# A change to a kernel

A Trainium2 kernel in raw Bass. Each change is traced through the code before it is run; then its result is given, and at the end why.

## The inputs

From the reference program:

~~~python
D_MODEL = 1024
BATCH = 1
SEQ = 256
DEPTH = 1
MOBA_HEAD_DIM = 64
MOBA_HEADS = (D_MODEL // 2) // MOBA_HEAD_DIM
MOBA_WIDTH = MOBA_HEADS * MOBA_HEAD_DIM
MOBA_BLOCK = 256
MOBA_TOPK = 3
Q_BLOCK = 128
GLA_HEADS = 4
GLA_VAL_DIM = (D_MODEL // 2) // GLA_HEADS
GLA_KEY_DIM = GLA_VAL_DIM // 2
GLA_VWIDTH = GLA_HEADS * GLA_VAL_DIM
GLA_KWIDTH = GLA_HEADS * GLA_KEY_DIM
GLA_GATE_RANK = 16
GLA_GATE_TAU = 16.0
GLA_CHUNK = 64
MIX_WIDTH = MOBA_WIDTH + GLA_VWIDTH
IN_COLS = 3 * MOBA_WIDTH + 2 * GLA_KWIDTH + 2 * GLA_VWIDTH + GLA_GATE_RANK
D_FF = 256 * ((8 * D_MODEL // 3 + 255) // 256)
CONV_WIDTH = 3
ROPE_THETA = 10000.0
EPS = 1e-6
CHUNK = 64
D_FF_2 = 2816
FFN_RES_WEIGHT = 0.5
ADA_SUBLAYERS = 3
ADA_WIDTH = ADA_SUBLAYERS * 3 * D_MODEL
MLA_HEADS = 8
MLA_Q_RANK = 256
MLA_KV_RANK = 128
MLA_NOPE = 64
MLA_ROPE = 32
MLA_V = 64
CA_HEADS = 8
CA_HEAD_DIM = 64
CA_LEFT_CHUNKS = 8
CA_BAND = CA_LEFT_CHUNKS + 1
MAX_REL_DIST = 256
CA_WIDTH = CA_HEADS * CA_HEAD_DIM
def setup_inputs(seed=0):
    out = dict(first_inputs(seed))
    for name, value in second_inputs(seed + 1).items():
        if name != "x":
            out[name + "_2"] = value
    return out
def setup_inputs(seed=0):
    import zlib
    import numpy as np
    out = dict(_drawn_inputs(seed))
    spreads = {}
    factors = {'attn_norm_g': 2.708,
     'b_gate': 3.076,
     'gla_norm_g': 6.217,
     'ffn_norm_g': 3.948,
     'conv_b': 3.994,
     'final_norm_g': 2.769,
     'mla_q_norm_2': 8.0,
     'mla_kv_norm_2': 3.218,
     'rel_bias_2': 4.312,
     'ffn2_norm_2': 3.782}
    for name, (base, spread) in spreads.items():
        noise = np.random.default_rng([zlib.crc32(name.encode()), seed]).standard_normal(out[name].shape)
        drawn = base * np.exp(spread * noise) if base else spread * noise
        out[name] = __import__('jax').numpy.asarray(drawn.astype(out[name].dtype))
    for name, factor in factors.items():
        out[name] = (out[name] * factor).astype(out[name].dtype)
    return out
~~~

## The kernel

This version passes the check below. Parts that the changes do not touch are left out, as marked.

~~~python
from contextlib import ExitStack
import numpy as np
import concourse.bass as bass
from concourse import mybir
P = 128
D = 1024
S = 256
KC = D // P
DFF = 2816
FT = DFF // P
HALF = 1024
NSLOT = 4
# ... lines 13 to 18 stand in the diff
GROUPS = [NEXT, NEXT, TILES, PAIRS, TILES, PAIRS, TILES, PAIRS]
RAW = 4
SW = S + 2
# ... lines 22 to 26 left out
C_OUT1 = C_IN1 + 12
# ... lines 28 to 59 left out
def build(nc, w, ada_w, x_in, cols_in, tab_in, gmask_in, glr_in, gup_in, bias_in, c_in, pos_in, out):
# ... lines 61 to 67 left out
    with ExitStack() as ctx:
        sb = lambda name, shape, dt=F32: ctx.enter_context(nc.sbuf_tensor(name, shape, dt))
        sem = lambda name: ctx.enter_context(nc.semaphore(name))
        raw = sb("raw", [P, NSLOT, HALF])
        w_hi = sb("w_hi", [P, NSLOT, HALF], F32R)
        w_lo = sb("w_lo", [P, NSLOT, HALF], F32R)
        X = sb("X", [P, KC, S])
        xn = sb("xn", [P, KC, S])
# ... lines 76 to 82 stand in the diff
        sd = sb("sd", [P, 2, S])
        epsc = sb("epsc", [P, 3])
        cols = sb("cols", [P, NCOL])
        tab = sb("tab", [P, NTAB])
        mean = sb("mean", [P, 3, P])
        ident = sb("ident", [P, P])
        mod = sb("mod", [P, 3, 24])
        modA = sb("modA", [P, 3, KC])
        cos2 = sb("cos2", [P, S])
# ... lines 92 to 107 left out
        ffn = phase([("act_hi", [P, FT, S], F32R), ("act_lo", [P, FT, S], F32R), ("cv", [P, 2, 2, SW], F32),
                     ("sg", [P, 2, S], F32), ("av", [P, 2, S], F32), ("raw_line", [P, 120], F32),
                     ("xr_h", [P, KC, XW], F32R), ("xr_l", [P, KC, XW], F32R), ("under_lat", [P, 256], F32),
                     ("gain_sq", [P, 3, S], F32), ("under_b2", [P, 3328], F32), ("ada_raw", [P, 4, HALF], F32), ("cact", [P, HALF], F32)])
        act_hi, act_lo, cv, sg, av, _, xr_h, xr_l, _, gain_sq, _, ada_raw, cact = ffn.values()
        b1 = phase([("qT", [P, 4, S], F32), ("kT", [P, 4, S], F32), ("mv", [P, 2, 512], F32),
                    ("gv", [P, 2, 512], F32), ("gq", [P, 2, S], F32), ("gk", [P, 2, S], F32),
                    ("gr", [P, 4, S], F32), ("G", [P, 2, S], F32), ("E", [P, 2, 2, S], F32),
                    ("QL", [P, 2, 2, S], F32), ("KL", [P, 2, 2, S], F32), ("AT0", [P, 4, S], F32),
                    ("AT1", [P, 4, P], F32), ("og", [P, 4, S], F32), ("qraw", [P, 2, 2 * S], F32),
                    ("rt", [P, 2, 2 * S], F32), ("glr", [P, S], F32), ("w_glr", [P, 128], F32),
# ... lines 119 to 125 stand in the diff
                    ("cak", [P, 4, S], F32), ("cav", [P, 2, 512], F32), ("l_sd", [P, 2, S], F32), ("kpr", [P, S], F32), ("qpr", [P, 2 * S], F32),
                    ("rt2", [P, 2 * S], F32), ("yh2", [P, 8, S], F32R), ("yl2", [P, 8, S], F32R),
                    ("sm2", [P, 2, 768], F32), ("pt2", [P, 2, 768], F32), ("st2", [P, 2, 3, 4], F32), ("line2", [P, 104], F32),
                    ("bm", [P, 8, S], F32), ("th", [P, 16, S], F32)],
                   early=[("lat", [P, 3, S], F32), ("latsq", [P, 3, S], F32), ("cqh", [P, 3, S], F32R), ("cql", [P, 3, S], F32R)])
        ps = ctx.enter_context(nc.psum_tensor("ps", [P, 8, 512], F32))
        x_landed = [sem(f"x_landed{i}") for i in range(4)]
        cols_landed, tab_landed, aux_landed, bias_landed = map(sem, ("cols_landed", "tab_landed", "aux_landed", "bias_landed"))
        pos_landed, gmask_landed = sem("pos_landed"), sem("gmask_landed")
        raw_landed = [sem(f"raw_landed{i}") for i in range(NSLOT)]
# ... lines 136 to 142 stand in the diff
        own_act, own_dve, own_pool = sem("own_act"), sem("own_dve"), sem("own_pool")
        cv_base, cv_gate, cv_own, av_done, sg_done, ah_done, act_ready, down_full = map(
            sem, ("cv_base", "cv_gate", "cv_own", "av_done", "sg_done", "ah_done", "act_ready", "down_full"))
        ones_ready, xg_done, raw_read = sem("ones_ready"), sem("xg_done"), sem("raw_read")
        c_landed, cact_ready, ada_used, mod_ready, gsq_done, sq_sum, gain_sum = map(
            sem, ("c_landed", "cact_ready", "ada_used", "mod_ready", "gsq_done", "sq_sum", "gain_sum"))
        trig_red, trig_done = sem("trig_red"), sem("trig_done")
        glr_done, glr_sb, gup_done, z_done, ls_done = map(sem, ("glr_done", "glr_sb", "gup_done", "z_done", "ls_done"))
        rot_done, rope_done = map(sem, ("rot_done", "rope_done"))
        lv_d, lv_e, lv_q, lv_k, lv_full, lv_copied = map(sem, ("lv_d", "lv_e", "lv_q", "lv_k", "lv_full", "lv_copied"))
        go_full, go_sq, go_ss, go_sd, go_rstd, go_spread, gr_silu, go_v, yg_hi, yg_ready = map(
            sem, ("go_full", "go_sq", "go_ss", "go_sd", "go_rstd", "go_spread", "gr_silu", "go_v", "yg_hi", "yg_ready"))
        at_s, at_m, at_e, at_n, at_t, at_p0, at_p1, at_o, at_yh, at_y = map(
            sem, ("at_s", "at_m", "at_e", "at_n", "at_t", "at_p0", "at_p1", "at_o", "at_yh", "at_y"))
        lat_sq, lat_ss, lat_sd, lat_v, lat_hi, lat_ready2, uq_full = map(
            sem, ("lat_sq", "lat_ss", "lat_sd", "lat_v", "lat_hi", "lat_ready2", "uq_full"))
        pe_rot, pe_done, br_used, br_done, mh_ready, ml_ready, bm_ready = map(
            sem, ("pe_rot", "pe_done", "br_used", "br_done", "mh_ready", "ml_ready", "bm_ready"))
        out_written = sem("out_written")
# ... lines 162 to 164 left out
        def col(name, j=0):
            return cols[:, COL[name] + j:COL[name] + j + 1]
        def over(ap, n):
            return ap.unsqueeze(1).to_broadcast([ap.shape[0], n, ap.shape[1]])
        def slot(h):
            return h % NSLOT
        xg = ada_raw[:, 0:2, :].rearrange("p a (b n) -> p (a b) n", n=S)
        def pair(a, p):
            return a[:, 2 * p:2 * p + 2, :]
        def tiles(a, k):
            return a[:, k[0]:k[0] + k[1], :]
        def later(a, l):
            if l >= LEVELS:
                return a
            if len(a.shape) == 2:
                return a.rearrange("p (m two q) -> p m two q", two=2, q=1 << l)[:, :, 1, :]
            return a.rearrange("p h (m two q) -> p h m two q", two=2, q=1 << l)[:, :, :, 1, :]
        def mix_out(o):
            return ps[:, 4 + o // 2, (o % 2) * S:(o % 2) * S + S]
        def ffn_out(o):
            return ps[:, 4 + o % 4, 0:S]
        def splits(m):
            return sum(len(g) for g in GROUPS[:m])
        def scaled(m):
            return sum(len(g) for g in GROUPS[:m] if g is not TILES)
        class Own:
            def __init__(self, eng, s):
                self.eng, self.s, self.n = eng, s, 0
            def mark(self, ins):
                ins.then_inc(self.s, 1)
                self.n += 1
            def wait(self):
                self.eng.wait_ge(self.s, self.n)
# ... lines 198 to 207 left out
        def _(sp):
            def load(h, k):
                sp.dma_start(raw[:, k, :], w[h, :, :] if isinstance(h, int) else w[ds(h, 1), :, :].rearrange("a p n -> (a p) n")).then_inc(raw_landed[k], 16)
            for p in range(4):
                sp.dma_start(pair(X, p), x_in[:, 2 * p:2 * p + 2, :]).then_inc(x_landed[p], 16)
# ... lines 213 to 221 left out
            for p in range(4):
                sp.wait_ge(resid_done, 5 * KC + 1 + p)
                sp.dma_start(out[:, 2 * p:2 * p + 2, :], pair(X, p)).then_inc(out_written, 16)
            sp.wait_ge(out_written, 64)
        @block.gpsimd
        def _(pool):
            own = Own(pool, own_pool)
            for j, n in enumerate((D, 256, 128)):
                ins = pool.memset(mean[:, j, :], 1.0 / n)
            ins.then_inc(mean_ready, 1)
            pool.memset(epsc[:, 0:1], EPS)
            pool.memset(epsc[:, 1:2], EPS * EPS)
            pool.memset(rstd_w[:, S:SW], 1.0).then_inc(ones_ready, 1)
            own.mark(pool.memset(ident[:, :], 0.0))
            own.wait()
            pool.affine_select(out=ident[:, :], in_=ident[:, :], compare_op=ALU.not_equal, fill=1.0, base=0,
                               pattern=[[-1, P]], channel_multiplier=1).then_inc(consts_ready, 1)
# ... lines 239 to 249 stand in the diff
                    evacuated(pool, 1)
                if l >= 2:
                    pool.wait_ge(lv_full, 2 * (l - 1))
                pool.tensor_tensor(b1["KL"][:, l % 2, :, :], b1["gk"][:, :, :], b1["E"][:, l % 2, :, :], ALU.mult).then_inc(lv_k, 1)
# ... lines 254 to 257 left out
            sums = {"plain": 0, "gain": 0}
            def add_squares(q, k, n=1):
                pool.wait_ge(sq_done, KC * q + k + n)
                if sums["plain"]:
                    pool.wait_ge(sq_sum, sums["plain"])
                pool.tensor_tensor(xn[:, 0:n, :], xn[:, 0:n, :], xn[:, k:k + n, :], ALU.add).then_inc(sq_sum, 1)
                sums["plain"] += 1
            def add_gain_squares(k):
                pool.wait_ge(gsq_done, k + 1)
                if sums["gain"]:
                    pool.wait_ge(gain_sum, sums["gain"])
                pool.tensor_tensor(gain_sq[:, 0, :], gain_sq[:, 0, :], gain_sq[:, 1 + k % 2, :], ALU.add).then_inc(gain_sum, 1)
# ... lines 270 to 272 left out
            pool.wait_ge(half_used, 2 * (C_OUT1 + 4))
            pool.dma_start(cact[:, :], c_in.to_broadcast([P, HALF])).then_inc(c_landed, 16)
# ... lines 275 to 291 left out
            for h in range(8):
                ins = pool.tensor_tensor(b2["bm"][:, h, :], b2["bm"][:, h, :], table("chunked", S), ALU.add)
# ... lines 294 to 303 left out
        def _(pe):
            def three(o, lh, ll, rh, rl, start, stop):
                pe.matmul(o, lh, rh, start=start, stop=False, skip_group_check=True)
                pe.matmul(o, lh, rl, start=False, stop=False, skip_group_check=True)
                return pe.matmul(o, ll, rh, start=False, stop=stop, skip_group_check=True)
            def keep_clock(bank, n):
                for _ in range(n):
                    pe.matmul(ps[:, bank, 0:3 * P], mean[:, 0, :], mean[:, :, :].rearrange("p a n -> p (a n)"), start=True, stop=True)
            def feature_tile(c, h, kc, first, last, shifted=False):
# ... lines 313 to 315 left out
                for f in range(2):
                    wc = slice((kc % 4) * 256 + f * P, (kc % 4) * 256 + f * P + P)
                    o = ps[:, raw_bank(c) + f, 0:n] if shifted else ps[:, u % 2, f * S:f * S + S]
                    m = three(o, w_hi[:, slot(h), wc], w_lo[:, slot(h), wc], vh[:, kc, 0:n], vl[:, kc, 0:n],
                              first and (shifted or f == 0), last)
                return m
            def first_two(c, m_x, between=None, sums=None, sums_at=2, shifted=False):
                u, h = bank_use(c), 2 * c
                starts = [k0 for k0, _ in GROUPS[m_x]]
                x_wait = splits(m_x)
                if c:
# ... lines 327 to 333 stand in the diff
                        pe.wait_ge(xl_ready, x_wait + 1 + starts.index(kc))
                    for j in range(2):
                        m = feature_tile(c + j, h + j, kc, kc == 0, False, shifted)
                        if kc == 3:
                            m.then_inc(half_used, 1)
# ... lines 339 to 342 left out
                for j in range(2):
# ... lines 344 to 348 left out
                    m.then_inc(half_used, 1)
            def chunk(c, i=0, tokens_out=False, halves=(0, 1), shifted=False, m_x=None):
                ah, al = xh, xl
# ... lines 352 to 355 left out
                for half in halves:
                    h = 2 * c + half
                    pe.wait_ge(lo_ready, h + 1 + 4 * i)
                    for k in range(4):
                        kc = 4 * half + k
                        first, last = half == 0 and k == 0, half == 1 and k == 3
                        if m_x and kc % 2 == 0:
                            pe.wait_ge(xl_ready, splits(m_x) + kc // 2 + 1)
                        if not tokens_out:
                            m = feature_tile(c, h, kc, first, last, shifted)
                            continue
                        for f in range(2):
# ... lines 368 to 370 left out
                            pe.matmul(o, ah[:, kc, a], w_hi[:, slot(h), wcol], start=first and f == 0, stop=False, skip_group_check=True)
                            pe.matmul(o, al[:, kc, a], w_hi[:, slot(h), wcol], start=False, stop=False, skip_group_check=True)
                            m = pe.matmul(o, ah[:, kc, a], w_lo[:, slot(h), wcol], start=False, stop=last, skip_group_check=True)
# ... lines 374 to 385 stand in the diff
                    pe.wait_ge(sq_done, KC * q + KC)
                for j, k in enumerate(tiles_left):
                    m = ones(ps[:, bank, 0:S], xn[:, k, :], j == 0, j == len(tiles_left) - 1)
                m.then_inc(ss_done, 1)
            def att_s(g, q, kt, pe_q=None, pe_k=None):
# ... lines 391 to 395 left out
                for o, qs, n in blocks:
                    for hh in range(2):
                        row = slice(64 * hh, 64 * hh + 64)
                        m = pe.matmul(ps[:, a + hh, o:o + n], q[row, t4, qs:qs + P], kt[row, t4, 0:n], start=o == 0, stop=pe_q is None and o > 0,
                                      skip_group_check=True)
                if pe_q is not None:
                    for o, qs, n in blocks:
                        for hh in range(2):
                            h = 2 * t4 + hh
                            row = slice(32 * (h % 4), 32 * (h % 4) + 32)
                            m = pe.matmul(ps[:, a + hh, o:o + n], pe_q[row, h // 4, qs:qs + P], pe_k[row, 0:n], start=False, stop=o > 0,
                                          skip_group_check=True)
# ... lines 408 to 433 left out
            def level(l):
# ... lines 435 to 444 left out
                for i, (ks, qs) in enumerate([(lo_, hi_)] if l == LEVELS else [(lo_, lo_), (hi_, hi_)]):
                    for ht in range(2):
                        for par in range(2):
                            o = ht * S + i * w
                            m = pe.matmul(ps[:, 2 + par, o:o + w], K(rows[par], ht, ks), Q(rows[par], ht, qs), start=True, stop=True,
                                          skip_group_check=True)
                    m.then_inc(lv_full, 1)
            def ffn_up(f, c0, m_x, sums=None):
# ... lines 453 to 458 left out
                    chunk(c0 + 3, shifted=True)
                    pe.wait_ge(xl_ready, splits(m_x + 2))
                with pe.Fori(0, (FT - n) // 2) as i:
                    for v in range(2):
                        chunk(c0 + n + v, i=i)
            def mix_half(h, rh, rl, start=False, ends_att=False):
                pe.wait_ge(lo_ready, h + 1)
                for o in range(KC):
                    wc = slice(o * P, o * P + P)
                    if ends_att and o == 4:
                        pe.wait_ge(at_y, 4)
                    m = three(mix_out(o), w_hi[:, slot(h), wc], w_lo[:, slot(h), wc], rh, rl, start and o % 2 == 0, False)
                m.then_inc(half_used, 1)
            def mix_ends(c, ah, al):
                for j in range(4):
                    h = 2 * c + 4 + j
                    pe.wait_ge(lo_ready, h + 1)
                    for o in (2 * j, 2 * j + 1):
# ... lines 477 to 482 stand in the diff
                ones(ps[:, 4, 0:S], xn[:, 0, :]).then_inc(ss_done, 1)
                pe.wait_ge(gain_sum, 7)
                ones(ps[:, 5, 0:S], gain_sq[:, 0, :]).then_inc(ss_done, 1)
            def sums_f2():
                pe.wait_ge(sq_sum, 18)
                ones(ps[:, 4, 0:S], xn[:, 0, :], True, False)
                ones(ps[:, 4, 0:S], xn[:, 1, :], False, True).then_inc(ss_done, 1)
            def ffn_down(f, c0):
                pe.wait_ge(act_ready, FT * f + FT - 4)
                for t in range(KC * FT):
# ... lines 493 to 497 left out
                    if ft == 0 and o >= 4:
                        pe.wait_ge(resid_done, KC * (1 + f + (f > 1)) + o - 3)
                    wc = slice((t % KC) * P, (t % KC) * P + P)
                    m = three(ffn_out(o), w_hi[:, slot(h), wc], w_lo[:, slot(h), wc], act_hi[:, ft, :], act_lo[:, ft, :], ft == 0, ft == FT - 1)
                    if t % KC == KC - 1:
                        m.then_inc(half_used, 1)
                    elif ft == FT - 1:
                        m.then_inc(down_full, 1)
            pe.wait_ge(mean_ready, 1)
# ... lines 507 to 541 left out
            for g in range(4):
# ... lines 543 to 549 left out
                else:
                    pe.wait_ge(lv_copied, 17)
                    evacuated(pe, 9)
                    for h in range(4):
                        o = (h % 2) * S
                        pe.matmul(ps[:, 2 + h // 2, o:o + S], b1["gv"][:, 0, h * P:h * P + P], b1["AT0"][:, 2 * (h % 2) + h // 2, :],
                                  start=h % 2 == 0, stop=False, skip_group_check=True)
                        m = pe.matmul(ps[:, 2 + h // 2, o + P:o + S], b1["gv"][:, 1, h * P:h * P + P], b1["AT1"][:, 2 * (h % 2) + h // 2, :],
                                      start=False, stop=True, skip_group_check=True)
                        if h % 2:
                            m.then_inc(go_full, 1)
                chunk(c, tokens_out=c < 10, halves=(1,))
                if g == 0:
# ... lines 563 to 571 stand in the diff
                    level(8)
            pe.wait_ge(at_y, 3)
# ... lines 574 to 590 stand in the diff
            ffn_down(1, C_DN[1])
            first_two(C_IN2, 4, sums=lambda: norm_end(3, 15, (0, 7), bank=6), sums_at=0, shifted=True)
            chunk(C_IN2 + 2, shifted=True)
# ... lines 594 to 597 left out
            for j in range(3):
                m = pe.matmul(ps[:, 2, (j // 2) * S:(j // 2) * S + S], mean[:, 1 + j // 2, :], b2["latsq"][:, j, :],
# ... lines 600 to 608 left out
            for j in range(5):
                u = bank_use(C_UQ) + j
                pe.wait_ge(bank_free[u % 2], u // 2)
                for f in range(2):
                    o = ps[:, u % 2, f * S:f * S + S]
                    if j < 3:
                        wc = slice((2 * j + f) * P, (2 * j + f) * P + P)
                        three(o, w_hi[:, slot(h), wc], w_lo[:, slot(h), wc], b2["cqh"][:, 0, :], b2["cql"][:, 0, :], f == 0, False)
                        m = three(o, w_hi[:, slot(h + 1), wc], w_lo[:, slot(h + 1), wc], b2["cqh"][:, 1, :], b2["cql"][:, 1, :], False, True)
                    else:
                        s_ = slot(h + j - 3)
                        wc = slice(768 + f * P, 768 + f * P + P)
# ... lines 621 to 661 left out
            for n in range(4):
# ... lines 663 to 670 left out
                for half in range(2):
                    h = 2 * c + half
                    pe.wait_ge(lo_ready, h + 1)
                    for k in range(2):
                        for f in range(4):
                            wc = slice(k * 512 + f * P, k * 512 + f * P + P)
                            kk = 4 * br + 2 * half + k
                            m = three(ps[:, 2 * ((n + 1) % 2) + f // 2, (f % 2) * S:(f % 2) * S + S], w_hi[:, slot(h), wc], w_lo[:, slot(h), wc],
                                      b2["yh2"][:, kk, :], b2["yl2"][:, kk, :], half == 0 and k == 0 and f % 2 == 0, half == 1 and k == 1)
                    m.then_inc(half_used, 1)
            for k in range(4):
                if k % 2 == 0:
                    pe.wait_ge(ml_ready, k // 2 + 1)
                mix_half(2 * C_OUT2 + k, xh[:, k, :], xl[:, k, :], start=k == 0)
            pe.wait_ge(ml_ready, 4)
# ... lines 686 to 692 stand in the diff
            f = nc.scalar.activation
            act.dma_start(b1["posi"][:, :], pos_in.to_broadcast([P, S])).then_inc(pos_landed, 16)
            act.dma_start(cols[:, :], cols_in).then_inc(cols_landed, 16)
            act.dma_start(b1["w_glr"][:, :], glr_in).then_inc(aux_landed, 16)
            act.dma_start(b1["w_gup"][:, :], gup_in).then_inc(aux_landed, 16)
            def hi(c, i=0, halves=(0, 1)):
                for half in halves:
                    h = 2 * c + half
                    act.wait_ge(raw_landed[slot(h)], (i + (h // NSLOT + 1)) * 16)
                    if not (isinstance(i, int) and h + 4 * i < NSLOT):
                        act.wait_ge(half_used, h - NSLOT + 1 + 4 * i)
                    f(w_hi[:, slot(h), :], raw[:, slot(h), :], ACT.Copy).then_inc(hi_ready, 1)
            def square(q, k, n=1):
                if q == 0:
                    act.wait_ge(x_landed[k // 2], 16)
                else:
                    act.wait_ge(resid_done, KC * (q - 1) + k + n)
                f(xn[:, k:k + n, :], X[:, k:k + n, :], ACT.Square).then_inc(sq_done, n)
            def gain_square(k):
                if k >= 3:
                    act.wait_ge(gain_sum, k - 2)
                f(gain_sq[:, 1 + k % 2 if k else 0, :], X[:, k, :], ACT.Square, scale=col("fin1_g", k)).then_inc(gsq_done, 1)
            def final_gain(k):
                f(xg[:, k, :], X[:, k, :], ACT.Copy, scale=col("fin2_g", k)).then_inc(xg_done, 1)
            def silu_table():
                f(epsc[:, 2:3], epsc[:, 0:1], ACT.Silu)
            def root_table():
                f(epsc[:, 2:3], epsc[:, 0:1], ACT.Sqrt)
# ... lines 721 to 726 stand in the diff
            def raw_hi(k, sub):
                f(xr_h[:, k, 0:S], X[:, k, :], ACT.Copy, scale=modA[:, sub, k:k + 1]).then_inc(xh_ready, 1)
            def norm_hi(m):
                for j, k in enumerate(NEXT):
                    act.wait_ge(xt_ready, scaled(m) + j + 1)
                    f(tiles(xh, k), tiles(xn, k), ACT.Copy).then_inc(xh_ready, 1)
            def pair_mod_hi(m, j, sub):
                act.wait_ge(xt_ready, scaled(m) + j + 1)
                for k in (2 * j, 2 * j + 1):
                    ins = f(xn[:, k, :], xn[:, k, :], ACT.Identity, scale=modA[:, sub, k:k + 1], bias=mod[:, sub, k:k + 1])
                own.mark(ins)
                own.wait()
                f(pair(xh, j), pair(xn, j), ACT.Copy).then_inc(xh_ready, 1)
            def full(c):
                act.wait_ge(half_used, 2 * c + 2 + (c in FIRST))
# ... lines 742 to 748 left out
            def att_exp(g, sm, st):
                act.wait_ge(at_m, g + 1)
                r = sm[:, g % 2, :]
                for j in range(4):
                    a = slice(j * P, j * P + P) if j < 2 else slice(256 + (j - 2) * S, 256 + (j - 2) * S + S)
                    ins = f(r[:, a], r[:, a], ACT.Exp, bias=st[:, g % 2, 0, j:j + 1], accum_out=st[:, g % 2, 1, j:j + 1])
# ... lines 755 to 767 left out
            def up_step(conv, fi, c, j, i=0):
# ... lines 769 to 771 left out
                if conv:
# ... lines 773 to 775 left out
                    for t2 in range(2):
# ... lines 777 to 779 left out
                        ins = f(cv[:, v, t2, 0:S], ps[:, b, t2 * S:t2 * S + S], ACT.Identity, scale=wcol, bias=bcol)
# ... lines 781 to 812 left out
            def ffn_down(fi, c0, q, last=False):
# ... lines 814 to 830 left out
                if last:
                    square(q, 6)
# ... lines 833 to 835 left out
                square(q, 7)
                if last:
                    final_gain(7)
            act.wait_ge(consts_ready, 1)
# ... lines 840 to 847 stand in the diff
            hi(1)
            act.wait_ge(pool_zero, 1)
# ... lines 850 to 858 left out
            for ht in range(2):
                ins = f(b1["QL"][:, 0, ht, :], ps[:, 3, ht * S:ht * S + S], ACT.Identity, bias=col("b_gate", ht))
            ins.then_inc(z_done, 1)
            act.wait_ge(z_done, 1)
            own.mark(f(b1["KL"][:, 0, :, :], b1["QL"][:, 0, :, :], ACT.Abs))
            own.wait()
            own.mark(f(b1["KL"][:, 0, :, :], b1["KL"][:, 0, :, :], ACT.Exp, scale=-1.0))
            own.wait()
            f(b1["KL"][:, 1, :, :], b1["KL"][:, 0, :, :], ACT.Ln, bias=1.0).then_inc(ls_done, 1)
# ... lines 868 to 878 left out
            sm1, st1, pt1, yh1 = b1["sm1"], b1["st1"], b1["pt1"], b1["yh1"]
# ... lines 880 to 889 left out
            for g in range(4):
# ... lines 891 to 898 left out
                if g == 3:
                    for j in range(2):
                        act.wait_ge(go_full, j + 1)
# ... lines 902 to 908 stand in the diff
                if g < 2:
                    vals(b1["gv"], c, g)
# ... lines 911 to 914 left out
            hi(C_OUT1 + 1, halves=(1,))
            for j in range(2):
                act.wait_ge(go_v, j + 1)
                f(b1["yh1"][:, 4 + 2 * j:6 + 2 * j, :], b1["og"][:, 2 * j:2 * j + 2, :], ACT.Copy).then_inc(yg_hi, 1)
            hi(C_OUT1 + 2)
# ... lines 920 to 929 stand in the diff
            f(cact[:, :], cact[:, :], ACT.Silu).then_inc(cact_ready, 1)
            conv_up(C_UP[0])
# ... lines 932 to 936 left out
            f(sd[:, 1, :], sd[:, 1, :], ACT.Sqrt, bias=epsc[:, 1:2]).then_inc(sd_done, 1)
            root(2, bank=4)
# ... lines 939 to 943 left out
            def raw_out(dst, c):
                u = bank_use(c)
                act.wait_ge(bank_free[u % 2], u // 2 + 1)
                for t in range(2):
                    ins = f(dst[:, t, :], cv[:, (c - C_IN2) % 2, t, 0:S], ACT.Identity, bias=cv[:, (c - C_IN2) % 2, t, S:S + 1])
                ins.then_inc(raw_read, 1)
# ... lines 950 to 1016 left out
            for p in range(4):
                act.wait_ge(br_done, p + 1)
                f(pair(xh, p), pair(xn, p), ACT.Copy).then_inc(mh_ready, 1)
# ... lines 1020 to 1025 left out
            for j in range(4):
                square(4, 2 * j, 2)
                raw_hi(2 * j, 2)
                raw_hi(2 * j + 1, 2)
                hi(C_UP[2] + j // 2, halves=(j % 2,))
# ... lines 1031 to 1037 stand in the diff
            v = nc.vector
            def lo(c, i=0, halves=(0, 1)):
                for half in halves:
                    h = 2 * c + half
                    dve.wait_ge(hi_ready, h + 1 + 4 * i)
                    v.tensor_tensor(w_lo[:, slot(h), :], raw[:, slot(h), :], w_hi[:, slot(h), :].bitcast(F32), ALU.subtract).then_inc(lo_ready, 1)
            def rstd_of(n, k=0, into=None):
# ... lines 1045 to 1055 stand in the diff
                lo(nxt, halves=halves[:-1])
                norm_lo(m, len(NEXT) - 1)
                lo(nxt, halves=halves[-1:])
            def norm_lo(m, j):
                dve.wait_ge(xh_ready, splits(m) + j + 1)
# ... lines 1061 to 1070 stand in the diff
                    v.tensor_tensor(xr_l[:, :, S:SW], mod[:, sub, 0:KC].unsqueeze(2).to_broadcast([P, KC, 2]), xr_h[:, :, S:SW].bitcast(F32), ALU.subtract)
                v.scalar_tensor_tensor(out=xr_l[:, k, 0:S], in0=X[:, k, :], scalar=modA[:, sub, k:k + 1], in1=xr_h[:, k, 0:S].bitcast(F32),
                                       op0=ALU.mult, op1=ALU.subtract).then_inc(xl_ready, 1)
            def norm_raw(n, twice=False):
                dve.wait_ge(ones_ready, 1)
                if twice:
                    dve.wait_ge(ss_done, n + 2)
                    own.mark(v.tensor_scalar(sd[:, 1, :], ps[:, 4, 0:S], EPS, None, ALU.mult))
                    own.wait()
                    v.tensor_tensor(sd[:, 1, :], ps[:, 5, 0:S], sd[:, 1, :], ALU.add).then_inc(eps_mixed, 1)
                rstd_of(n, 1 if twice else 0)
            def pair_mult(p):
                v.tensor_tensor(pair(xn, p), pair(X, p), over(rstd[:, :], 2), ALU.mult).then_inc(xt_ready, 1)
            def pair_lo(m, p):
                dve.wait_ge(xh_ready, splits(m) + p + 1)
                v.tensor_tensor(pair(xl, p), pair(xn, p), pair(xh, p).bitcast(F32), ALU.subtract).then_inc(xl_ready, 1)
            def full(c):
                dve.wait_ge(half_used, 2 * c + 2)
# ... lines 1089 to 1099 stand in the diff
                if fi == 1:
                    own.mark(v.scalar_tensor_tensor(out=X[:, o, :], in0=X[:, o, :], scalar=col("fin1_g", o), in1=rstd_x[:, :], op0=ALU.mult, op1=ALU.mult))
                if o % 4 == 3:
                    dve.wait_ge(half_used, 2 * c0 + FT // 2 * (o // 4 + 1))
                else:
                    dve.wait_ge(down_full, 6 * fi + o + 1 - (o > 3))
                if fi == 1:
                    own.wait()
                if gate is None:
                    v.tensor_tensor(X[:, o, :], ffn_out(o), X[:, o, :], ALU.add).then_inc(resid_done, 1)
                else:
                    v.scalar_tensor_tensor(out=X[:, o, :], in0=ffn_out(o), scalar=mod[:, gate, 16 + o:17 + o], in1=X[:, o, :],
                                           op0=ALU.mult, op1=ALU.add).then_inc(resid_done, 1)
# ... lines 1113 to 1182 left out
            def att_norm(g, sm, st):
# ... lines 1184 to 1187 left out
                for j in range(4):
                    a = slice(j * P, j * P + P) if j < 2 else slice(256 + (j - 2) * S, 256 + (j - 2) * S + S)
                    ins = v.tensor_scalar(r[:, a], r[:, a], st[:, g % 2, 2, j:j + 1], None, ALU.mult)
# ... lines 1191 to 1200 left out
            def level_d(l):
# ... lines 1202 to 1205 left out
                G = b1["G"][:, :, :].rearrange("p a (m q) -> p (a m) q", q=2 * p)
                E = b1["E"][:, l % 2, :, :].rearrange("p a (m q) -> p (a m) q", q=2 * p)
# ... lines 1208 to 1215 left out
            def level_copy(l):
# ... lines 1217 to 1219 left out
                for i in range(1 if l == LEVELS else 2):
# ... lines 1221 to 1225 left out
                    src = ps[:, 2:4, :].rearrange("p r (t n) -> p (r t) n", t=2)[:, :, i * w:i * w + w]
                    if l == LEVELS:
                        v.tensor_copy(b1["AT0"][:, :, P:S], src).then_inc(lv_copied, 1)
                    else:
                        dst = b1["AT0"][:, :, 0:P] if i == 0 else b1["AT1"][:, :, :]
                        mask = over(b1["gmask"][:, min(l, LEVELS), :], 4)
                        if l < LEVELS:
                            dst, mask = later(dst, l), later(mask, l)
                            src = src.rearrange("p h (m q) -> p h m q", q=1 << l)
                        v.copy_predicated(dst, mask, src).then_inc(lv_copied, 1)
            def up_step(conv, fi, c, j, i=0):
# ... lines 1237 to 1240 left out
                if conv:
                    dve.wait_ge(cv_base, n)
                    src = lambda t2, k: ps[:, b, t2 * S:t2 * S + S - k]
# ... lines 1244 to 1247 left out
                    for t2 in range(2):
                        dve.wait_ge(cv_own, 3 * (j + 1) + 6 * i - 2 + t2)
                        ins = v.scalar_tensor_tensor(out=y(t2, 2), in0=src(t2, 2), scalar=tap(t2, 2), in1=y(t2, 2), op0=ALU.mult, op1=ALU.add)
# ... lines 1251 to 1264 left out
                ah = act_hi[:, ds(i * 2 + j, 1), :].rearrange("p a n -> p (a n)")
                al = act_lo[:, ds(i * 2 + j, 1), :].rearrange("p a n -> p (a n)")
# ... lines 1267 to 1332 left out
            def ada_mod(s):
                dve.wait_ge(ada_used, 24 * s + 16)
                own.mark(v.tensor_tensor(mod[:, s, 0:16], mod[:, s, 0:16], cols[:, COL["b_ada"] + 24 * s:COL["b_ada"] + 24 * s + 16], ALU.add))
                own.wait()
                g = COL[("f1_g", "mix_g", "f2_g")[s]]
                ins = v.scalar_tensor_tensor(out=modA[:, s, :], in0=mod[:, s, 8:16], scalar=1.0, in1=cols[:, g:g + KC], op0=ALU.add, op1=ALU.mult)
                if s == 0:
                    own.mark(ins)
                    own.wait()
                    g = COL["fin1_g"]
                    ins = v.tensor_tensor(modA[:, s, :], modA[:, s, :], cols[:, g:g + KC], ALU.mult)
                ins.then_inc(mod_ready, 1)
                dve.wait_ge(mod_ready, s + 1)
            def ada_gate(s):
                dve.wait_ge(ada_used, 24 * s + 24)
                g = COL["b_ada"] + 24 * s + 16
                own.mark(v.tensor_tensor(mod[:, s, 16:24], mod[:, s, 16:24], cols[:, g:g + KC], ALU.add))
                own.wait()
# ... lines 1351 to 1357 stand in the diff
            rope_trig(0)
            lo(3)
            rope_trig(1)
            dve.wait_ge(ls_done, 1)
            own.mark(v.scalar_tensor_tensor(out=b1["E"][:, 0, :, :], in0=b1["QL"][:, 0, :, :], scalar=0.0, in1=b1["KL"][:, 1, :, :],
                                            op0=ALU.min, op1=ALU.subtract))
            own.mark(v.memset(b1["E"][:, 1, 0, :], 1.0))
            own.wait()
            for ht in range(2):
                ins = v.tensor_tensor_scan(b1["G"][:, ht, :], b1["E"][:, 1, 0, :], b1["E"][:, 0, ht, :], 0.0, ALU.mult, ALU.add)
            own.mark(ins)
            own.wait()
            sm1, st1, pt1, yh1, yl1 = b1["sm1"], b1["st1"], b1["pt1"], b1["yh1"], b1["yl1"]
# ... lines 1371 to 1398 left out
            for g in range(4):
# ... lines 1400 to 1411 left out
                    level_d(7)
                if g < 2:
# ... lines 1414 to 1420 stand in the diff
                v.tensor_tensor(b1["yl1"][:, 4 + 2 * j:6 + 2 * j, :], b1["og"][:, 2 * j:2 * j + 2, :],
                                b1["yh1"][:, 4 + 2 * j:6 + 2 * j, :].bitcast(F32), ALU.subtract).then_inc(yg_ready, 1)
            lo(C_OUT1 + 1)
            for j in range(2):
                a = b1["og"][:, 2 * j:2 * j + 2, :]
                dve.wait_ge(go_spread, j + 1)
                for h in (2 * j, 2 * j + 1):
                    ins = v.scalar_tensor_tensor(out=b1["og"][:, h, :], in0=b1["og"][:, h, :], scalar=col("gla_g", h),
                                                 in1=ps[:, 2 - 2 * j, (h % 2) * S:(h % 2) * S + S], op0=ALU.mult, op1=ALU.mult)
                own.mark(ins)
                own.wait()
                dve.wait_ge(gr_silu, 1)
                v.tensor_tensor(a, a, b1["gr"][:, 2 * j:2 * j + 2, :], ALU.mult).then_inc(go_v, 1)
# ... lines 1434 to 1493 left out
            for j in range(3):
                ins = v.scalar_tensor_tensor(out=lat[:, j, :], in0=lat[:, j, :], scalar=col("q_g", j) if j < 2 else col("kv_g"),
# ... lines 1496 to 1652 left out
def _columns(a):
    col = lambda v: np.asarray(v).reshape(-1, P).T
# ... lines 1655 to 1699 left out
~~~

## The check

Each version is built for the chip and then run in the instruction-level simulator with its race detector on. The run must end, and the outputs must be finite and agree with the reference within bounds. A version can fail by a data race, a semaphore race, a deadlock, NaN or inf, wrong values, a read of memory that it has not written, or a refusal by the build. The simulator fills memory that was never written with NaN and refuses most reads of bytes that still belong to an earlier tile.

## Change 1, to the kernel above

~~~diff
--- before.py
+++ after.py
@@ -13,6 +13,7 @@
 EPS = 1e-6
 NEG = -1e30
 IDLE = 6
+IDLE_SPREAD = 2
 NEXT = [(0, 1), (1, 1), (2, 2), (4, 2), (6, 2)]
 PAIRS = [(0, 2), (2, 2), (4, 2), (6, 2)]
 TILES = [(k, 1) for k in range(KC)]
@@ -76,7 +77,8 @@
         sb("off_line", [P, 112])
         xh = sb("xh", [P, KC, S], F32R)
         xl = sb("xl", [P, KC, S], F32R)
-        sb("on_line", [P, 78])
+        sb("on_line", [P, 76])
+        rstd_t = sb("rstd_t", [P, 2])
         rstd_w = sb("rstd_w", [P, SW])
         rstd = rstd_w[:, 0:S]
         rstd_x = sb("rstd_x", [P, S])
@@ -119,7 +121,7 @@
                     ("w_gup", [P, S], F32), ("gmask", [P, 8, P], I32), ("g_sd", [P, 4, S], F32),
                     ("yh1", [P, 8, S], F32R), ("yl1", [P, 8, S], F32R), ("sm1", [P, 2, 768], F32),
                     ("pt1", [P, 2, 768], F32), ("st1", [P, 2, 3, 4], F32),
-                    ("g_rstd", [P, S], F32), ("g_pick", [P, 4, P], F32),
+                    ("g_rstd", [P, S], F32),
                     ("posi", [P, S], I32)])
         b2 = phase([("qn", [P, 4, S], F32), ("qpe", [P, 2, S], F32), ("nk", [P, 4, S], F32),
                     ("kpe", [P, S], F32), ("v2", [P, 2, 512], F32), ("caq", [P, 4, S], F32),
@@ -136,7 +138,8 @@
         ada_landed = [sem(f"ada_landed{i}") for i in range(4)]
         hi_ready, lo_ready, half_used = sem("hi_ready"), sem("lo_ready"), sem("half_used")
         bank_free = [sem("bank0_free"), sem("bank1_free")]
-        pick_ready, mean_ready, consts_ready, pool_zero = sem("pick_ready"), sem("mean_ready"), sem("consts_ready"), sem("pool_zero")
+        mean_ready, consts_ready, pool_zero = sem("mean_ready"), sem("consts_ready"), sem("pool_zero")
+        rstd_spread, out6_full = sem("rstd_spread"), sem("out6_full")
         resid_done, sq_done, ss_done, sd_done, rstd_done, eps_mixed = map(
             sem, ("resid_done", "sq_done", "ss_done", "sd_done", "rstd_done", "eps_mixed"))
         xt_ready, xh_ready, xl_ready = map(sem, ("xt_ready", "xh_ready", "xl_ready"))
@@ -239,11 +242,6 @@
             pool.memset(b1["glr"][:, :], 0.0).then_inc(pool_zero, 1)
             pool.memset(b1["AT0"][:, :, :], 0.0).then_inc(pool_zero, 1)
             pool.memset(b1["AT1"][:, :, :], 0.0).then_inc(pool_zero, 1)
-            own.mark(pool.memset(b1["g_pick"][:, :, :], 0.0))
-            own.wait()
-            for h in range(4):
-                pool.memset(b1["g_pick"][32 * h:32 * h + 1, h, :], 1.0).then_inc(pick_ready, 1)
-            pool.wait_ge(pick_ready, 4)
             for l in range(LEVELS + 1):
                 pool.wait_ge(lv_e, l + 1)
                 if l == 0:
@@ -327,7 +325,7 @@
                     for j in range(2):
                         pe.wait_ge(bank_free[(u + j) % 2], (u + j) // 2)
                 if not shifted:
-                    keep_clock(u % 2, IDLE)
+                    keep_clock(u % 2, IDLE_SPREAD)
                 pe.wait_ge(lo_ready, h + 2)
                 for kc in range(4):
                     if kc in starts:
@@ -374,12 +372,33 @@
                     m.then_inc(half_used, 1)
             def ones(o, src, start=True, stop=True):
                 return pe.matmul(o, mean[:, 0, :], src, start=start, stop=stop, skip_group_check=True)
+            def token_sums(k, first, last):
+                for t in range(2):
+                    m = pe.matmul(ps[:, 2, t:t + 1], xn[:, k, t * P:t * P + P], mean[:, 0, 0:1], start=first and t == 0, stop=last, skip_group_check=True)
+                return m
+            def spread(o, src, start):
+                return pe.matmul(o, src.to_broadcast([P, P]), ident[:, :], start=start, stop=True, skip_group_check=True)
+            def norm_spread(n):
+                pe.wait_ge(rstd_done, n + 1)
+                for t in range(2):
+                    m = spread(ps[:, 2, t * P:t * P + P], rstd_t[:, t:t + 1], t == 0)
+                m.then_inc(rstd_spread, 1)
             def norm_start():
                 for k in range(KC):
                     if k % 2 == 0:
                         pe.wait_ge(sq_done, k + 2)
-                    m = ones(ps[:, 2, 0:S], xn[:, k, :], k == 0, k == KC - 1)
+                    m = token_sums(k, k == 0, k == KC - 1)
                 m.then_inc(ss_done, 1)
+                pe.wait_ge(consts_ready, 1)
+                norm_spread(0)
+            def norm_tokens(n, q, added, tiles_left):
+                pe.wait_ge(sq_sum, added)
+                for j, k in enumerate(tiles_left):
+                    if k >= 6:
+                        pe.wait_ge(sq_done, KC * q + k + 1)
+                    m = token_sums(k, j == 0, j == len(tiles_left) - 1)
+                m.then_inc(ss_done, 1)
+                norm_spread(n)
             def norm_end(q, added, tiles_left, bank=2):
                 pe.wait_ge(sq_sum, added)
                 if 7 in tiles_left:
@@ -477,6 +496,8 @@
                         for k in range(4):
                             wc = slice((o % 2) * 512 + k * P, (o % 2) * 512 + k * P + P)
                             m = three(mix_out(o), w_hi[:, slot(h), wc], w_lo[:, slot(h), wc], ah[:, 4 + k, :], al[:, 4 + k, :], False, k == 3)
+                        if o == 6:
+                            m.then_inc(out6_full, 1)
                     m.then_inc(half_used, 1)
             def sums_fin1():
                 pe.wait_ge(sq_sum, 9)
@@ -563,9 +584,10 @@
                     evacuated(pe, 7)
                 if g == 3:
                     for h in range(4):
-                        pe.wait_ge(go_sq, h // 2 + 1)
-                        m = pe.matmul(ps[32 * h:32 * h + 32, 2, 0:S], mean[:, 2, 0:32], b1["g_sd"][:, h, :], start=True, stop=True,
-                                      skip_group_check=True)
+                        pe.wait_ge(go_sq, 2)
+                        for t in range(2):
+                            m = pe.matmul(ps[:, 2, 2 * h + t:2 * h + t + 1], b1["g_sd"][:, h, t * P:t * P + P], mean[:, 2, 0:1],
+                                          start=h == 0 and t == 0, stop=True, skip_group_check=True)
                     m.then_inc(go_ss, 1)
                 att_o(g, b1["pt1"], b1["mv"])
                 if g == 2:
@@ -574,17 +596,17 @@
             for k in range(4):
                 mix_half(2 * C_OUT1 + k, b1["yh1"][:, k, :], b1["yl1"][:, k, :], start=k == 0, ends_att=k == 0)
                 if k == 0:
-                    pe.wait_ge(pick_ready, 4)
                     pe.wait_ge(go_rstd, 1)
                     evacuated(pe, bank_use(10))
                     for h in range(4):
-                        m = pe.matmul(ps[:, 2 - 2 * (h // 2), (h % 2) * S:(h % 2) * S + S], b1["g_pick"][:, h, :], b1["g_rstd"][:, :],
-                                      start=h % 2 == 0, stop=True, skip_group_check=True)
+                        for t in range(2):
+                            o = (h % 2) * S + t * P
+                            m = spread(ps[:, 2 - 2 * (h // 2), o:o + P], b1["g_rstd"][:, 2 * h + t:2 * h + t + 1], h % 2 == 0 and t == 0)
                         if h % 2:
                             m.then_inc(go_spread, 1)
             pe.wait_ge(yg_ready, 2)
             mix_ends(C_OUT1, b1["yh1"], b1["yl1"])
-            norm_end(1, 2, (0, 1, 6, 7))
+            norm_tokens(1, 1, 2, (0, 1, 6, 7))
             ffn_up(0, C_UP[0], 1)
             ffn_down(0, C_DN[0])
             ffn_up(1, C_UP[1], 2, sums_fin1)
@@ -686,7 +708,7 @@
             mix_ends(C_OUT2, xh, xl)
             ffn_up(2, C_UP[2], 6, sums_f2)
             ffn_down(2, C_DN[2])
-            norm_end(5, 24, (0, 7))
+            norm_tokens(6, 5, 24, (0, 7))
         @block.scalar
         def _(act):
             own = Own(act, own_act)
@@ -721,6 +743,9 @@
             def root(n, bank=2):
                 act.wait_ge(ss_done, n + 1)
                 f(sd[:, 0, :], ps[:, bank, 0:S], ACT.Sqrt, bias=epsc[:, 0:1]).then_inc(sd_done, 1)
+            def root_tokens(n):
+                act.wait_ge(ss_done, n + 1)
+                f(sd[:, 0, 0:2], ps[:, 2, 0:2], ACT.Sqrt, bias=epsc[:, 0:1]).then_inc(sd_done, 1)
             def raw_shift(sub):
                 act.wait_ge(mod_ready, sub + 1)
                 f(xr_h[:, :, S:SW], mod[:, sub, 0:KC].unsqueeze(2).to_broadcast([P, KC, 2]), ACT.Copy)
@@ -840,8 +865,9 @@
             root_table()
             for j in range(4):
                 square(0, 2 * j, 2)
-            hi(0)
-            root(0)
+            hi(0, halves=(0,))
+            root_tokens(0)
+            hi(0, halves=(1,))
             act.dma_start(tab[:, :], tab_in).then_inc(tab_landed, 16)
             act.dma_start(b1["gmask"][:, :, :], gmask_in).then_inc(gmask_landed, 16)
             norm_hi(0)
@@ -902,7 +928,7 @@
                         f(b1["og"][:, 2 * j:2 * j + 2, :], bank2(2 + j), ACT.Copy)
                         f(b1["g_sd"][:, 2 * j:2 * j + 2, :], bank2(2 + j), ACT.Square).then_inc(go_sq, 1)
                     act.wait_ge(go_ss, 1)
-                    f(b1["g_rstd"][:, :], ps[:, 2, 0:S], ACT.Sqrt, bias=epsc[:, 0:1]).then_inc(go_sd, 1)
+                    f(b1["g_rstd"][:, 0:8], ps[:, 2, 0:8], ACT.Sqrt, bias=epsc[:, 0:1]).then_inc(go_sd, 1)
                 att_yh(g, yh1, g)
                 if g == 3:
                     hi(C_OUT1 + 1, halves=(0,))
@@ -920,10 +946,12 @@
             hi(C_OUT1 + 3)
             root_table()
             for j in range(4):
-                square(1, 2 * j, 2)
                 if j < 3:
+                    square(1, 2 * j, 2)
                     hi(C_UP[0] + j // 2, halves=(j % 2,))
-            root(1)
+            square(1, 6)
+            square(1, 7)
+            root_tokens(1)
             hi(C_UP[0] + 1, halves=(1,))
             norm_hi(1)
             act.wait_ge(c_landed, 16)
@@ -1031,7 +1059,7 @@
             root(5, bank=4)
             mod_up(2, C_UP[2], 7, 2)
             ffn_down(2, C_DN[2], 5, last=True)
-            root(6)
+            root_tokens(6)
         @block.vector
         def _(dve):
             own = Own(dve, own_dve)
@@ -1045,11 +1073,17 @@
                 dve.wait_ge(sd_done, n + 1)
                 v.reciprocal(rstd[:, :] if into is None else into, sd[:, k, :]).then_inc(rstd_done, 1)
                 dve.wait_ge(rstd_done, n + 1)
+            def rstd_tokens(n):
+                dve.wait_ge(sd_done, n + 1)
+                v.reciprocal(rstd_t[:, :], sd[:, 0, 0:2]).then_inc(rstd_done, 1)
             def norm_plain(n, m, gain, nxt, halves=(0, 1)):
-                rstd_of(n)
+                rstd_tokens(n)
+                if n == 0:
+                    lo(0, halves=(1,))
+                dve.wait_ge(rstd_spread, n + 1)
                 for j, (k0, n_) in enumerate(NEXT):
                     for k in range(k0, k0 + n_):
-                        ins = v.scalar_tensor_tensor(out=xn[:, k, :], in0=X[:, k, :], scalar=col(gain, k), in1=rstd[:, :], op0=ALU.mult, op1=ALU.mult)
+                        ins = v.scalar_tensor_tensor(out=xn[:, k, :], in0=X[:, k, :], scalar=col(gain, k), in1=ps[:, 2, 0:S], op0=ALU.mult, op1=ALU.mult)
                     ins.then_inc(xt_ready, 1)
                     if j:
                         norm_lo(m, j - 1)
@@ -1061,10 +1095,11 @@
                 k = NEXT[j]
                 v.tensor_tensor(tiles(xl, k), tiles(xn, k), tiles(xh, k).bitcast(F32), ALU.subtract).then_inc(xl_ready, 1)
             def norm_last(n):
-                rstd_of(n)
+                rstd_tokens(n)
+                dve.wait_ge(rstd_spread, 3)
                 for p in range(4):
                     dve.wait_ge(xg_done, 2 * p + 2)
-                    v.tensor_tensor(pair(X, p), pair(xg, p), over(rstd[:, :], 2), ALU.mult).then_inc(resid_done, 1)
+                    v.tensor_tensor(pair(X, p), pair(xg, p), over(ps[:, 2, 0:S], 2), ALU.mult).then_inc(resid_done, 1)
             def raw_lo(m, k, sub):
                 dve.wait_ge(xh_ready, splits(m) + k + 1)
                 if k == 0:
@@ -1089,11 +1124,19 @@
                 return bank_use(c) % 2
             two = lambda ap: ap.rearrange("p (a n) -> p a n", a=2)
             def mix_resid(c, j, gate=None):
-                dve.wait_ge(half_used, 2 * c + 5 + j)
-                if gate is None:
+                if j < 3:
+                    dve.wait_ge(half_used, 2 * c + 5 + j)
+                if gate is None and j < 3:
                     v.tensor_tensor(pair(X, j), two(ps[:, 4 + j, :]), pair(X, j), ALU.add).then_inc(resid_done, 2)
                     return
                 for o in (2 * j, 2 * j + 1):
+                    if o == 6:
+                        dve.wait_ge(out6_full, 1 if gate is None else 2)
+                    elif o == 7:
+                        dve.wait_ge(half_used, 2 * c + 8)
+                    if gate is None:
+                        v.tensor_tensor(X[:, o, :], mix_out(o), X[:, o, :], ALU.add).then_inc(resid_done, 1)
+                        continue
                     v.scalar_tensor_tensor(out=X[:, o, :], in0=mix_out(o), scalar=mod[:, gate, 16 + o:17 + o], in1=X[:, o, :],
                                            op0=ALU.mult, op1=ALU.add).then_inc(resid_done, 1)
             def ffn_resid(fi, c0, o, gate):
@@ -1351,7 +1394,7 @@
                 own.mark(v.tensor_scalar(mod[:, s, 16:24], mod[:, s, 16:24], 0.5, None, ALU.mult))
                 own.wait()
             dve.wait_ge(cols_landed, 16)
-            lo(0)
+            lo(0, halves=(0,))
             norm_plain(0, 0, "attn_g", 1)
             dve.wait_ge(pos_landed, 16)
             lo(2)
@@ -1414,7 +1457,7 @@
                     level_q(6 + g)
                 if g == 3:
                     dve.wait_ge(go_sd, 1)
-                    v.reciprocal(b1["g_rstd"][:, :], b1["g_rstd"][:, :]).then_inc(go_rstd, 1)
+                    v.reciprocal(b1["g_rstd"][:, 0:8], b1["g_rstd"][:, 0:8]).then_inc(go_rstd, 1)
                 att_y(g, yh1, yl1, g)
             def gla_lo(j):
                 dve.wait_ge(yg_hi, j + 1)
~~~

### Trace

1. The diff, in order.
 - `IDLE_SPREAD = 2` is added.
 - `on_line` goes from 78 to 76 words, and `rstd_t` [P,2] is new.
 - `g_pick` leaves b1, so `posi` moves down 512 words.
 - `pick_ready` goes; `rstd_spread` and `out6_full` come. The Pool setup of `g_pick` goes.
 - `keep_clock` makes 2 trips.
 - PE gains `token_sums`, `spread`, `norm_spread` and `norm_tokens`, all in bank 2; `norm_start` uses them.
 - `mix_ends` increments `out6_full` after o=6.
 - The GLA sums go to bank 2, columns 0:8; its spread goes to banks 2 and 0.
 - `norm_end` becomes `norm_tokens` for norms 1 and 6.
 - ACT gains `root_tokens`, splits `hi(0)`, narrows `g_rstd` to 8 columns and splits square(1,6)/(1,7).
 - DVE gains `rstd_tokens`. `norm_plain` and `norm_last` read bank 2, and `mix_resid` splits o=6 and o=7.

2. Layout. 76+2 words replace 78, so the sum of the declared sizes is unchanged. In b1, the fields up to `st1` end at word 24216 and `g_rstd` at 24472. `posi` is now 24472..24728. In ffn, `ada_raw` spans 22144..26240, so it covers the old `posi` place (24984..25240) as well as the new one. `posi` feeds the rope work at the start, long before the ada phase. The move creates no new neighbour among the printed phases.

3. Token sums. `pe.matmul(ps[:, 2, t:t + 1], xn[:, k, t * P:t * P + P], mean[:, 0, 0:1], start=first and t == 0, ...)`. Trip k=0, t=0 clears the bank's written bits and writes column 0. Does t=1, without start, add stale data? Its column bit was just cleared, and the Trainium skill page on PSUM says a clear bit means overwrite. k=3 adds to both columns; k=7 closes them. Partition p holds the mean square of token t*128+p. The eight GLA columns `2 * h + t` work alike with one start at h=0, t=0.

4. Spread. `src.to_broadcast([P, P])` is stationary and `ident` is moving, so out[m,n] = sum over p of r[p]*ident[p,n] = r[n]. That is the per-token row in every partition. t=0 has start and t=1 fills columns 128:256 with clear bits. `ident` is guarded by `pe.wait_ge(consts_ready, 1)`, which the affine_select increments. For GLA, h=0 and h=1 fill 0, 128, 256, 384 of bank 2, and h=2 and h=3 the same of bank 0, with start at h=0 and h=2. The consumer's `(h % 2) * S` agrees.

5. Does the spread overwrite sums that ACT still reads? ACT reads `ps[:, 2, 0:2]` and increments sd_done; DVE waits n+1 and increments rstd_done; PE waits `rstd_done, n + 1`. Ordered for n=0, 1 and 6. GLA has the same chain through go_sd and go_rstd. Its reciprocal writes `g_rstd[:, 0:8]`, exactly the columns spread.

6. Deadlock at the start? ACT: squares, half 0 to hi_ready 1, then ss_done 1. DVE: half 0, sd_done 1, reciprocal. PE waits rstd_done 1, then spreads. DVE then does `lo(0, halves=(1,))`, which needs hi_ready 2; ACT gives that after root_tokens without waiting on DVE. No cycle. `rstd_spread` reaches 1, 2, 3 at norms 0, 1, 6; the waits are 1, 2 and 3.

7. Bank 2 is now held by DVE through `norm_plain`. Can PE reuse it too early? The idle matmuls write bank u%2, thus 0 or 1. The last `norm_lo` follows all reads on the strict FIFO vector queue, so a full xl_ready count covers them. Uses inside omitted lines 507-541 are not shown. `rstd_t` is rewritten at norm 1 only after DVE waited for spread 0.

8. Operands. `scalar_tensor_tensor` takes X from SBUF and one PSUM input; `norm_last` takes `pair(xg, p)` and one PSUM input, broadcast by step 0. One PSUM tensor input is the stated maximum, so both hold. `tensor_tensor` writes SBUF.

9. Norm 1 counts. The squares bring sq_done to 14, then 15 and 16. `norm_tokens` waits 8+6+1=15 and 8+7+1=16. `sq_sum` 2 covers tiles 2..5 folded into 0 and 1. square(1,6) waits resid_done 7 and square(1,7) waits 8; `mix_resid` gives 2, 4, 6, 7, 8. Norm 6: tile 7 waits 48, as `norm_end` did. Removing `pick_ready` removes every printed wait on it, and Pool's Own counter keeps itself consistent.

10. `mix_resid` for j=3. PE in `mix_ends`, j=3: o=6 ends with `if o == 6: m.then_inc(out6_full, 1)`, and PE goes straight on to o=7 with four k trips of three matmuls. DVE waits `out6_full` for 1 and issues `v.tensor_tensor(X[:, o, :], mix_out(o), ...)`. Are these in different banks? `mix_out(o)` is `ps[:, 4 + o // 2, (o % 2) * S:...]`: o=6 gives bank 7, columns 0:256; o=7 gives bank 7, columns 256:512. Same bank, all 128 partitions.

11. Does anything hold PE back before o=7? The only wait, `lo_ready, h + 1`, stands before the o loop. Does anything hold DVE until o=7 is done? `half_used, 2 * c + 8` comes only in the `elif o == 7` branch, after the o=6 read is issued; the old unconditional wait covered both tiles. So a DVE read and twelve PE writes of bank 7 are unordered. The Trainium skill page on PSUM says two engines in one bank and quadrant collide even at disjoint columns, and that PSUM must be guarded by bank and quadrant, not by address.

12. Could the bytes save it? The columns are disjoint, and o=7 continues an accumulation with start False, so no written bits are cleared and a byte-only view is clean. The second call has the same shape: `out6_full` 2 with a gate, and `mix_ends(C_OUT2, xh, xl)` again puts o=7 in bank 7.

13. Do printed lines use one bank this way already? `ffn_out(o)` gives each output its own bank, `go_full` and `go_spread` fire once per finished bank, and the old `mix_resid` waited for the whole pair. `level` does increment lv_full between two column ranges of banks 2 and 3, but DVE's wait is in omitted lines, so that stays unsettled.

14. Weighing. The arithmetic, counts and start flags of the token norms close. What remains is bank 7: PE writes output 7 while DVE reads output 6, with no semaphore between them, first at the first mixer's residual. The forecast is a PSUM bank conflict there. The doubt is whether the detector judges disjoint columns by bank.

Verdict before the run: it fails with a data race (chance of passing: 42 in 100).

### Result

The version failed with a data race.

~~~text
PsumBankConflict: PSUM bank conflict (core 0): DVE READ(ps) and the earlier PE WRITE(ps) both use PSUM bank 7, partitions 0-31, and nothing orders them: the earlier instruction is PE instruction #955 and engine DVE is only synchronized with PE instructions through #943.
Prior Instruction I-1472 :  PE Matmult out=[dt.float32@ps_set+3840:[[4096, 128], [1, 256]]] in=[dt.float32r@yh1_set+1792:[[2048, 128], [1, 256]], dt.float32r@w_lo_set+3968:[[4096, 128], [1, 128]]] start_tensor_calc=False stop_tensor_calc=True tile_size=(128, 128) tile_position=(0, 0)  update:S[half_used]++1
Current Instruction I-7105 : DVE TensorTensor wait:S[out6_full]>=1 out=[dt.float32@X_set+1536:[[2048, 128], [1, 256]]] in=[dt.float32@ps_set+3584:[[4096, 128], [1, 256]], dt.float32@X_set+1536:[[2048, 128], [1, 256]]] op=AluOpType.add  update:S[resid_done]++1
~~~

## Trying a fix

Steps 10 and 11 found this: PE #943 ends output 6, and #955, twelve matmuls later, ends output 7 at `ps` word 3840; DVE reads word 3584 in the same bank 7. Both tiles need `half_used` at `2 * c + 8`, in the gated call too.

~~~diff
--- before.py
+++ after.py
@@ -140,5 +140,5 @@
         bank_free = [sem("bank0_free"), sem("bank1_free")]
         mean_ready, consts_ready, pool_zero = sem("mean_ready"), sem("consts_ready"), sem("pool_zero")
-        rstd_spread, out6_full = sem("rstd_spread"), sem("out6_full")
+        rstd_spread = sem("rstd_spread")
         resid_done, sq_done, ss_done, sd_done, rstd_done, eps_mixed = map(
             sem, ("resid_done", "sq_done", "ss_done", "sd_done", "rstd_done", "eps_mixed"))
@@ -497,6 +497,4 @@
                             wc = slice((o % 2) * 512 + k * P, (o % 2) * 512 + k * P + P)
                             m = three(mix_out(o), w_hi[:, slot(h), wc], w_lo[:, slot(h), wc], ah[:, 4 + k, :], al[:, 4 + k, :], False, k == 3)
-                        if o == 6:
-                            m.then_inc(out6_full, 1)
                     m.then_inc(half_used, 1)
             def sums_fin1():
@@ -1125,14 +1123,9 @@
             two = lambda ap: ap.rearrange("p (a n) -> p a n", a=2)
             def mix_resid(c, j, gate=None):
-                if j < 3:
-                    dve.wait_ge(half_used, 2 * c + 5 + j)
+                dve.wait_ge(half_used, 2 * c + 5 + j)
                 if gate is None and j < 3:
                     v.tensor_tensor(pair(X, j), two(ps[:, 4 + j, :]), pair(X, j), ALU.add).then_inc(resid_done, 2)
                     return
                 for o in (2 * j, 2 * j + 1):
-                    if o == 6:
-                        dve.wait_ge(out6_full, 1 if gate is None else 2)
-                    elif o == 7:
-                        dve.wait_ge(half_used, 2 * c + 8)
                     if gate is None:
                         v.tensor_tensor(X[:, o, :], mix_out(o), X[:, o, :], ALU.add).then_inc(resid_done, 1)
~~~

For j=3 the wait `2 * c + 5 + j` is again `2 * c + 8`, reached when PE finishes output 7, so bank 7 has no writer left at either read, in both mixers. The tiles still post `resid_done` separately, so the waits for 7 and 8 behind `square(1, 6)` and `square(1, 7)` hold. No cycle is added, since the kernel before the change waited there too. What could remain is a later conflict over bank 2 in norm 1 or 6, which the stop hid. Chance of passing: 83 in 100.

The patched version passed the check.

The run confirms that the restored wait removes the reported conflict, and the check found no other fault behind it; the patched version was not run on a chip. The patch cures the fault for both mixers, though no run tested the gated call alone. It gives up the overlap of output 6's residual with PE's work on output 7, and `out6_full` with it. The split `resid_done` counts remain.

## Why change 1 failed

The deciding rule is that two engines may not use one PSUM bank and quadrant at once, even at disjoint columns. It stands in the Trainium skill's PSUM page, and the check applies it. Before the change, the unconditional `half_used` wait covered both outputs of a pair. By that page a chip could be harmed too: overlap in time of a TensorE write and a VectorE read there raises `PSUM_COLLISION` and mostly corrupts the read.

The trace in hindsight. The forecast was right, and steps 10 and 11 decided it. Step 13 is false in "`ffn_out(o)` gives each output its own bank": `4 + o % 4` makes outputs o and o+4 share one, separated by the `resid_done` wait. Step 1's "all in bank 2" is too wide for `spread`, which the GLA code also uses in bank 0, as a later line of that step says. Step 9's "tiles 2..5 folded into 0 and 1" and step 7's bank 2 reuse rested partly on left-out lines. Step 14's doubt is settled: the detector judges by bank and partitions, not by columns. Step 12's gated call had the same fault in the code; the run stopped earlier, and the patched version does not have it.

To carry over. When a wait is moved so that a PSUM output can be read early, compute the bank and the quadrants of that read and of every access that another engine may make meanwhile. Where both the bank and a quadrant are shared, a wait must order the two accesses, even at disjoint columns.
